# Ordering of the MoE slot-index setup on the Vector engine against the Tensor engine's transposes in PSUM banks 6 and 7

A Trainium2 kernel in raw Bass, reviewed for correctness before it was run.

## The reference

~~~python
import jax, jax.numpy as jnp
from jax import lax
import numpy as np
D_MODEL = 1024
BATCH = 1
SEQ = 256
DEPTH = 2
LRU_WIDTH = 512
LRU_BLOCKS = 8
LRU_BLOCK = LRU_WIDTH // LRU_BLOCKS
LRU_C = 8.0
CONV_WIDTH = 4
RWKV_HEADS = 8
RWKV_HEAD = 64
RWKV_WIDTH = RWKV_HEADS * RWKV_HEAD
W_LORA = 64
A_LORA = 64
G_LORA = 128
LN_X_EPS = 1e-5 * RWKV_HEAD
MLSTM_HEADS = 8
MLSTM_HEAD = 128
MLSTM_WIDTH = MLSTM_HEADS * MLSTM_HEAD
MLSTM_CHUNK = 128
D_FF = 2816
N_EXPERTS = 8
TOP_K = 2
EXPERT_BLOCK = 256
RMS_EPS = 1e-6
EVEN_IN = 2 * LRU_WIDTH + 3 * RWKV_WIDTH + W_LORA + A_LORA + G_LORA
ODD_IN = 2 * MLSTM_WIDTH + 2 * MLSTM_HEADS
kernel_name = 'hybrid_rglru_rwkv7_mlstm_moe'
def rms_norm(x, w):
    x32 = x.astype(jnp.float32)
    y = x32 * lax.rsqrt(jnp.mean(x32 * x32, axis=-1, keepdims=True) + RMS_EPS)
    return y.astype(x.dtype) * w
def causal_dwconv(x, w, b):
    y = lax.conv_general_dilated(
        x, w[:, None, :].astype(x.dtype), window_strides=(1,),
        padding=[(w.shape[0] - 1, 0)],
        dimension_numbers=('NWC', 'WIO', 'NWC'),
        feature_group_count=x.shape[-1])
    return y + b
def token_shift(x):
    return jnp.pad(x, ((0, 0), (1, 0), (0, 0)))[:, :-1]
def swiglu(x, w1, w3, w2):
    return (jax.nn.silu(x @ w1) * (x @ w3)) @ w2
def linear_recurrence(a, b):
    def combine(l, r):
        return l[0] * r[0], r[0] * l[1] + r[1]
    return lax.associative_scan(combine, (a, b), axis=1)[1]
def rg_lru(xc, gate_a_w, gate_a_b, gate_x_w, gate_x_b, lam):
    B, S, _ = xc.shape
    xb = xc.reshape(B, S, LRU_BLOCKS, LRU_BLOCK)
    r = jax.nn.sigmoid(jnp.einsum('bsgi,gij->bsgj', xb, gate_a_w).reshape(B, S, LRU_WIDTH) + gate_a_b)
    i = jax.nn.sigmoid(jnp.einsum('bsgi,gij->bsgj', xb, gate_x_w).reshape(B, S, LRU_WIDTH) + gate_x_b)
    log_a = -LRU_C * r * jax.nn.softplus(-lam)
    is_first = (jnp.arange(S) == 0)[None, :, None]
    mult = jnp.where(is_first, 1.0, jnp.sqrt(-jnp.expm1(2.0 * log_a)))
    return linear_recurrence(jnp.exp(log_a), mult * i * xc)
def rwkv7_scan(r, w, k, v, kk, a):
    B, S, H, N = r.shape
    def step(state, inp):
        r_t, w_t, k_t, v_t, kk_t, a_t = inp
        sa = jnp.einsum('bhvk,bhk->bhv', state, -kk_t)
        state = (state * w_t[:, :, None, :]
                 + sa[..., None] * (kk_t * a_t)[:, :, None, :]
                 + v_t[..., None] * k_t[:, :, None, :])
        return state, jnp.einsum('bhvk,bhk->bhv', state, r_t)
    xs = tuple(jnp.moveaxis(t, 1, 0) for t in (r, w, k, v, kk, a))
    _, y = lax.scan(step, jnp.zeros((B, H, N, N), jnp.float32), xs)
    return jnp.moveaxis(y, 0, 1)
def rwkv7_mix(p_rw, shift_mu, w0, w_up, a0, a_up, g_up, k_k, k_a, r_k, ln_x_w, ln_x_b):
    B, S, _ = p_rw.shape
    p = p_rw.astype(jnp.float32)
    p = p + shift_mu * (token_shift(p) - p)
    cuts = [RWKV_WIDTH, 2 * RWKV_WIDTH, 3 * RWKV_WIDTH, 3 * RWKV_WIDTH + W_LORA,
            3 * RWKV_WIDTH + W_LORA + A_LORA]
    r, k, v, xw, xa, xg = jnp.split(p, cuts, axis=-1)
    w_log = -jax.nn.softplus(-(w0 + jnp.tanh(xw) @ w_up)) - 0.5
    decay = jnp.exp(-jnp.exp(w_log))
    a = jax.nn.sigmoid(a0 + xa @ a_up)
    g = jax.nn.sigmoid(xg) @ g_up
    def heads(t):
        return t.reshape(B, S, RWKV_HEADS, RWKV_HEAD)
    kk = heads(k * k_k)
    kk = kk / jnp.maximum(jnp.sqrt(jnp.sum(kk * kk, axis=-1, keepdims=True)), 1e-12)
    r, k, v, decay, a = heads(r), heads(k), heads(v), heads(decay), heads(a)
    k = k * (1.0 + (a - 1.0) * k_a.reshape(RWKV_HEADS, RWKV_HEAD))
    y = rwkv7_scan(r, decay, k, v, kk, a)
    mu = jnp.mean(y, axis=-1, keepdims=True)
    var = jnp.mean(jnp.square(y - mu), axis=-1, keepdims=True)
    y = ((y - mu) * lax.rsqrt(var + LN_X_EPS)).reshape(B, S, RWKV_WIDTH) * ln_x_w + ln_x_b
    bonus = jnp.sum(r * k * r_k, axis=-1, keepdims=True) * v
    y = y + bonus.reshape(B, S, RWKV_WIDTH)
    return y * g
def mlstm_chunkwise(q, k, v, ig, logf):
    B, H, S, dk = q.shape
    dv = v.shape[-1]
    L = MLSTM_CHUNK
    nc = S // L
    q = q * (dk ** -0.5)
    def chunks(t):
        return jnp.moveaxis(t.reshape(t.shape[:2] + (nc, L) + t.shape[3:]), 2, 0)
    causal = jnp.tril(jnp.ones((L, L), dtype=bool))
    def step(carry, inp):
        C, n, m = carry
        qc, kc, vc, igc, lfc = inp
        b = jnp.cumsum(lfc, axis=-1)
        dlog = jnp.where(causal, b[..., :, None] - b[..., None, :] + igc[..., None, :], -jnp.inf)
        inter = b + m[..., None]
        m_t = jnp.maximum(inter, jnp.max(dlog, axis=-1))
        dmat = jnp.exp(dlog - m_t[..., None])
        s = jnp.einsum('bhtd,bhsd->bhts', qc, kc) * dmat
        sc = jnp.exp(inter - m_t)
        num = sc[..., None] * jnp.einsum('bhtd,bhde->bhte', qc, C) + jnp.einsum('bhts,bhse->bhte', s, vc)
        den = sc * jnp.einsum('bhtd,bhd->bht', qc, n) + jnp.sum(s, axis=-1)
        h = num / jnp.maximum(jnp.abs(den), jnp.exp(-m_t))[..., None]
        b_last = b[..., -1]
        wlog = b_last[..., None] - b + igc
        m_new = jnp.maximum(b_last + m, jnp.max(wlog, axis=-1))
        wts = jnp.exp(wlog - m_new[..., None])
        dec = jnp.exp(b_last + m - m_new)
        C = dec[..., None, None] * C + jnp.einsum('bhs,bhsd,bhse->bhde', wts, kc, vc)
        n = dec[..., None] * n + jnp.einsum('bhs,bhsd->bhd', wts, kc)
        return (C, n, m_new), h
    init = (jnp.zeros((B, H, dk, dv), jnp.float32), jnp.zeros((B, H, dk), jnp.float32),
            jnp.zeros((B, H), jnp.float32))
    _, h = lax.scan(step, init, (chunks(q), chunks(k), chunks(v), chunks(ig), chunks(logf)))
    return jnp.moveaxis(h, 0, 2).reshape(B, H, S, dv)
def moe_swiglu(xn, w_router, w1, w3, w2):
    B, S, D = xn.shape
    T = B * S
    M = T * TOP_K
    xt = xn.reshape(T, D)
    logits = (xt @ w_router).astype(jnp.float32)
    top_logit, top_idx = lax.top_k(logits, TOP_K)
    gates = jax.nn.softmax(top_logit, axis=-1)
    flat_e = top_idx.reshape(-1)
    flat_tok = jnp.repeat(jnp.arange(T, dtype=jnp.int32), TOP_K)
    order = jnp.argsort(flat_e)
    sorted_e = flat_e[order]
    sorted_tok = flat_tok[order]
    sorted_g = gates.reshape(-1)[order]
    counts = jnp.bincount(flat_e, length=N_EXPERTS)
    padded = ((counts + EXPERT_BLOCK - 1) // EXPERT_BLOCK) * EXPERT_BLOCK
    start = jnp.cumsum(counts) - counts
    pend = jnp.cumsum(padded)
    pstart = pend - padded
    dest = pstart[sorted_e] + (jnp.arange(M) - start[sorted_e])
    P = ((M + EXPERT_BLOCK - 1) // EXPERT_BLOCK + N_EXPERTS) * EXPERT_BLOCK
    nblk = P // EXPERT_BLOCK
    buf = jnp.zeros((P, D), xn.dtype).at[dest].set(xt[sorted_tok])
    blk_e = jnp.clip(jnp.searchsorted(pend, jnp.arange(nblk) * EXPERT_BLOCK, side='right'),
                     0, N_EXPERTS - 1)
    def expert_block(args):
        xb, e = args
        return swiglu(xb, w1[e], w3[e], w2[e])
    yb = lax.map(expert_block, (buf.reshape(nblk, EXPERT_BLOCK, D), blk_e))
    y_slot = yb.reshape(P, D)[dest] * sorted_g[:, None].astype(xn.dtype)
    out = jnp.zeros((T, D), xn.dtype).at[sorted_tok].add(y_slot)
    return out.reshape(B, S, D)
def even_layer(x, norm_mix, w_in, conv_w, conv_b, gate_a_w, gate_a_b, gate_x_w, gate_x_b,
               lam, shift_mu, w0, w_up, a0, a_up, g_up, k_k, k_a, r_k, ln_x_w, ln_x_b,
               w_out, norm_ffn, ffn_w1, ffn_w3, ffn_w2):
    xn = rms_norm(x, norm_mix)
    p = xn @ w_in
    lru_x = p[..., :LRU_WIDTH]
    lru_gate = p[..., LRU_WIDTH:2 * LRU_WIDTH]
    p_rw = p[..., 2 * LRU_WIDTH:]
    xc = causal_dwconv(lru_x, conv_w, conv_b).astype(jnp.float32)
    h = rg_lru(xc, gate_a_w, gate_a_b, gate_x_w, gate_x_b, lam)
    y_lru = h * jax.nn.gelu(lru_gate.astype(jnp.float32), approximate=True)
    y_rw = rwkv7_mix(p_rw, shift_mu, w0, w_up, a0, a_up, g_up, k_k, k_a, r_k, ln_x_w, ln_x_b)
    y = jnp.concatenate([y_lru, y_rw], axis=-1).astype(x.dtype)
    x = x + y @ w_out
    return x + swiglu(rms_norm(x, norm_ffn), ffn_w1, ffn_w3, ffn_w2)
def odd_layer(x, norm_mix, w_in, conv_w, conv_b, wq, wk, wv, ig_b, fg_b, mh_norm_w, w_out,
              norm_ffn, router, moe_w1, moe_w3, moe_w2):
    B, S, _ = x.shape
    xn = rms_norm(x, norm_mix)
    p = xn @ w_in
    x_m = p[..., :MLSTM_WIDTH]
    z = p[..., MLSTM_WIDTH:2 * MLSTM_WIDTH]
    ig_pre = p[..., 2 * MLSTM_WIDTH:2 * MLSTM_WIDTH + MLSTM_HEADS]
    fg_pre = p[..., 2 * MLSTM_WIDTH + MLSTM_HEADS:]
    xc = jax.nn.silu(causal_dwconv(x_m, conv_w, conv_b))
    xch = xc.reshape(B, S, MLSTM_HEADS, MLSTM_HEAD)
    q = jnp.einsum('bshi,hij->bhsj', xch, wq).astype(jnp.float32)
    k = jnp.einsum('bshi,hij->bhsj', xch, wk).astype(jnp.float32)
    v = jnp.einsum('bshi,hij->bhsj', x_m.reshape(B, S, MLSTM_HEADS, MLSTM_HEAD), wv).astype(jnp.float32)
    ig = jnp.moveaxis((ig_pre + ig_b).astype(jnp.float32), 2, 1)
    logf = jnp.moveaxis(jax.nn.log_sigmoid((fg_pre + fg_b).astype(jnp.float32)), 2, 1)
    h = jnp.moveaxis(mlstm_chunkwise(q, k, v, ig, logf), 1, 2)
    h = h * lax.rsqrt(jnp.mean(h * h, axis=-1, keepdims=True) + RMS_EPS)
    h = h.reshape(B, S, MLSTM_WIDTH) * mh_norm_w
    h = jax.nn.sigmoid(z.astype(jnp.float32)) * h
    x = x + h.astype(x.dtype) @ w_out
    return x + moe_swiglu(rms_norm(x, norm_ffn), router, moe_w1, moe_w3, moe_w2)
def setup_inputs(seed: int = 0) -> dict:
    key = jax.random.key(seed)
    ks = iter(jax.random.split(key, 64))
    D = D_MODEL
    def nrm(shape, scale):
        return scale * jax.random.normal(next(ks), shape, jnp.float32)
    def gain(n):
        return 1.0 + nrm((n,), 0.05)
    u = jax.random.uniform(next(ks), (LRU_WIDTH,), jnp.float32, 0.9, 0.999)
    base = u ** (1.0 / LRU_C)
    lam = jnp.log(base) - jnp.log1p(-base)
    return {
        'x': nrm((BATCH, SEQ, D), 1.0),
        'l0_norm_mix': gain(D),
        'l0_w_in': nrm((D, EVEN_IN), D ** -0.5),
        'l0_conv_w': nrm((CONV_WIDTH, LRU_WIDTH), CONV_WIDTH ** -0.5),
        'l0_conv_b': nrm((LRU_WIDTH,), 0.02),
        'l0_gate_a_w': nrm((LRU_BLOCKS, LRU_BLOCK, LRU_BLOCK), LRU_BLOCK ** -0.5),
        'l0_gate_a_b': nrm((LRU_WIDTH,), 0.1),
        'l0_gate_x_w': nrm((LRU_BLOCKS, LRU_BLOCK, LRU_BLOCK), LRU_BLOCK ** -0.5),
        'l0_gate_x_b': nrm((LRU_WIDTH,), 0.1),
        'l0_lru_lambda': lam,
        'l0_shift_mu': jax.random.uniform(next(ks), (EVEN_IN - 2 * LRU_WIDTH,), jnp.float32),
        'l0_w0': jnp.linspace(-6.0, 1.0, RWKV_WIDTH, dtype=jnp.float32) + nrm((RWKV_WIDTH,), 0.1),
        'l0_w_up': nrm((W_LORA, RWKV_WIDTH), 0.1),
        'l0_a0': nrm((RWKV_WIDTH,), 0.1),
        'l0_a_up': nrm((A_LORA, RWKV_WIDTH), 0.1),
        'l0_g_up': nrm((G_LORA, RWKV_WIDTH), G_LORA ** -0.5),
        'l0_k_k': 0.85 + nrm((RWKV_WIDTH,), 0.05),
        'l0_k_a': gain(RWKV_WIDTH),
        'l0_r_k': nrm((RWKV_HEADS, RWKV_HEAD), 0.1),
        'l0_ln_x_w': gain(RWKV_WIDTH),
        'l0_ln_x_b': nrm((RWKV_WIDTH,), 0.02),
        'l0_w_out': nrm((LRU_WIDTH + RWKV_WIDTH, D), (LRU_WIDTH + RWKV_WIDTH) ** -0.5),
        'l0_norm_ffn': gain(D),
        'l0_ffn_w1': nrm((D, D_FF), D ** -0.5),
        'l0_ffn_w3': nrm((D, D_FF), D ** -0.5),
        'l0_ffn_w2': nrm((D_FF, D), D_FF ** -0.5),
        'l1_norm_mix': gain(D),
        'l1_w_in': nrm((D, ODD_IN), D ** -0.5),
        'l1_conv_w': nrm((CONV_WIDTH, MLSTM_WIDTH), CONV_WIDTH ** -0.5),
        'l1_conv_b': nrm((MLSTM_WIDTH,), 0.02),
        'l1_wq': nrm((MLSTM_HEADS, MLSTM_HEAD, MLSTM_HEAD), MLSTM_HEAD ** -0.5),
        'l1_wk': nrm((MLSTM_HEADS, MLSTM_HEAD, MLSTM_HEAD), MLSTM_HEAD ** -0.5),
        'l1_wv': nrm((MLSTM_HEADS, MLSTM_HEAD, MLSTM_HEAD), MLSTM_HEAD ** -0.5),
        'l1_ig_b': nrm((MLSTM_HEADS,), 0.1),
        'l1_fg_b': jnp.linspace(3.0, 6.0, MLSTM_HEADS, dtype=jnp.float32) + nrm((MLSTM_HEADS,), 0.1),
        'l1_mh_norm_w': gain(MLSTM_WIDTH),
        'l1_w_out': nrm((MLSTM_WIDTH, D), MLSTM_WIDTH ** -0.5),
        'l1_norm_ffn': gain(D),
        'l1_router': nrm((D, N_EXPERTS), D ** -0.5),
        'l1_moe_w1': nrm((N_EXPERTS, D, D_FF), D ** -0.5),
        'l1_moe_w3': nrm((N_EXPERTS, D, D_FF), D ** -0.5),
        'l1_moe_w2': nrm((N_EXPERTS, D_FF, D), D_FF ** -0.5),
        'final_norm': gain(D),
    }
def reference(x, l0_norm_mix, l0_w_in, l0_conv_w, l0_conv_b, l0_gate_a_w, l0_gate_a_b,
              l0_gate_x_w, l0_gate_x_b, l0_lru_lambda, l0_shift_mu, l0_w0, l0_w_up, l0_a0,
              l0_a_up, l0_g_up, l0_k_k, l0_k_a, l0_r_k, l0_ln_x_w, l0_ln_x_b, l0_w_out,
              l0_norm_ffn, l0_ffn_w1, l0_ffn_w3, l0_ffn_w2,
              l1_norm_mix, l1_w_in, l1_conv_w, l1_conv_b, l1_wq, l1_wk, l1_wv, l1_ig_b,
              l1_fg_b, l1_mh_norm_w, l1_w_out, l1_norm_ffn, l1_router, l1_moe_w1,
              l1_moe_w3, l1_moe_w2, final_norm):
    layer_params = [
        (l0_norm_mix, l0_w_in, l0_conv_w, l0_conv_b, l0_gate_a_w, l0_gate_a_b, l0_gate_x_w,
         l0_gate_x_b, l0_lru_lambda, l0_shift_mu, l0_w0, l0_w_up, l0_a0, l0_a_up, l0_g_up,
         l0_k_k, l0_k_a, l0_r_k, l0_ln_x_w, l0_ln_x_b, l0_w_out, l0_norm_ffn, l0_ffn_w1,
         l0_ffn_w3, l0_ffn_w2),
        (l1_norm_mix, l1_w_in, l1_conv_w, l1_conv_b, l1_wq, l1_wk, l1_wv, l1_ig_b, l1_fg_b,
         l1_mh_norm_w, l1_w_out, l1_norm_ffn, l1_router, l1_moe_w1, l1_moe_w3, l1_moe_w2),
    ]
    for layer in range(DEPTH):
        if layer % 2 == 0:
            x = even_layer(x, *layer_params[layer])
        else:
            x = odd_layer(x, *layer_params[layer])
    return rms_norm(x, final_norm)
_drawn_inputs = setup_inputs
def setup_inputs(seed=0):
    import zlib
    import numpy as np
    out = dict(_drawn_inputs(seed))
    spreads = {}
    factors = {'l1_conv_b': 3.163, 'l1_ig_b': 64.0}
    for name, (base, spread) in spreads.items():
        noise = np.random.default_rng([zlib.crc32(name.encode()), seed]).standard_normal(out[name].shape)
        drawn = base * np.exp(spread * noise) if base else spread * noise
        out[name] = __import__('jax').numpy.asarray(drawn.astype(out[name].dtype))
    for name, factor in factors.items():
        out[name] = (out[name] * factor).astype(out[name].dtype)
    return out
~~~

## The kernel before

This version failed with a data race:

~~~text
PsumBankConflict: PSUM bank conflict (core 0): DVE READ(ps) and the earlier PE WRITE(ps) both use PSUM bank 7, partitions 0-31, and nothing orders them: the earlier instruction is PE instruction #2324 and engine DVE is only synchronized with PE instructions through #2322. Two engines may not access one 2048-byte PSUM bank within the same 32-partition quadrant at the same time, reads included and whether or not their bytes overlap (here partitions 0-127 on PE and 0-127 on DVE): the bank is one single-ported RAM per partition and the hardware does not arbitrate. On trn2 the NEFF runs to completion and NRT reports TRAINIUM_NC_ERROR_TYPE_PSUM_COLLISION (NRT_EXEC_COMPLETED_WITH_ERR, code 1004), a colliding read can return corrupted data and a colliding Activation or DVE write is mostly dropped; measured for every pairing of a PE write, an Activation read or write and a DVE read or write in one block, clean across quadrants and across banks. Order the two with a semaphore wait, or put them on different banks. (neuron-cc's scheduler fences such pairs, in a pass concourse does not run; Tile serializes the accesses to each PSUM bank.)
Prior Instruction I-7852 :  PE Matmult out=[dt.float32@ps_set+3968:[[4096, 128], [1, 128]]] in=[dt.float32@cf_set+386:[[1898, 128], [1, 128]], dt.float32@S_set+4512:[[15456, 128], [1, 128]]] start_tensor_calc=True stop_tensor_calc=True is_transpose=True tile_size=(128, 128) tile_position=(0, 0)  update:S[sgt_done]++1
[cut]
~~~

Parts that the change does not touch are left out, as marked.

~~~python
from contextlib import ExitStack
import numpy as np
import concourse.bass as bass
from concourse import mybir
ALU = mybir.AluOpType
ACT = mybir.ActivationFunctionType
AX = mybir.AxisListType
F32 = mybir.dt.float32
I32 = mybir.dt.int32
U32 = mybir.dt.uint32
U8 = mybir.dt.uint8
P = 128
T = 256
D = 1024
KD = D // P
CH = T // P
F = 2816
NF = F // P
RS = NF // 2
NPAIR = NF // 2
ND = KD // 2
NPROD = 7
STARTS = 7
P1, P6, P5, P7, P4, P2, P3 = range(1, NPROD + 1)
E = 8
HD = 64
L = 64
NC = T // L
LV = 6
DECAY = float(np.exp(-0.5))
SLOTS = 96
PASSES = -(-T // SLOTS)
HALF = F // 2
QN = HALF // 4
NB = QN // 32
STAGES = 2 * E
UNITS = STAGES * KD
PAIRED = E * NB
USLOTS = 10
OVER_SLOTS = 6
DSLOTS = 8
OVER_PAIRS = 6
GATHERS = ((0, 1), (1, 4), (4, 8))
SMALL = (1, 4, 7)
SMALL_CAP = 64
ROWS_AT, PAIR6_AT = 4, 6
ORDER = [7] + [SMALL.index(p) if p in SMALL else len(SMALL) + [q for q in range(1, E) if q not in SMALL].index(p) for p in range(1, E)]
VECS = {}
NV = 0
# ... lines 50 to 56 left out
EPS, MEAN_D, ONES, BLK, IDENT, BLKM, SU, FLOOR, IOTA, ROWS = [2 * (i > 0) + P * (i - (i > 0)) for i in range(10)]
MASKS, LOW, EYE = ROWS + P, ROWS + 2 * P, ROWS + 2 * P + (LV - 1) * L
MEANS, PICK = EYE + L, EYE + L + 32
TOK, QUARTER, EVEN, ODD = [PICK + 32 + i for i in (0, 2, 4, 5)]
RANKS, FIRST_KEY, SHORT, CAPS = [PICK + 40 + E * i for i in range(4)]
ROWS_LAST = PICK + 40 + 4 * E
NCONST = ROWS_LAST + P
# ... lines 64 to 99 left out
def hybrid_rglru_rwkv7_mlstm_moe(nc, A, out):
    ctx = ExitStack()
    with ctx:
        def sb(name, shape, dt=F32):
            return ctx.enter_context(nc.sbuf_tensor(name, shape, dt))
        def sem(name):
            return ctx.enter_context(nc.semaphore(name))
        REG = RS * D
        W = sb("W", [P, 3 * REG + D])
        RA, RB, RC = 0, REG, 2 * REG
        x = sb("x", [P, KD, T])
        xn = sb("xn", [P, KD, T])
        SN = 12900
        SLOT9, PAIR4, PAIR5, PAIR6 = 12640, 8544, 10592, 6496
        S = sb("S", [P, SLOT9 + 8 * QN])
# ... lines 115 to 119 left out
        ps = ctx.enter_context(nc.psum_tensor("ps", [P, 8, 512], F32))
# ... lines 121 to 129 left out
        WIN_BLOCKS = [(20, 2), (12, 2), (14, 2), (8, 4), (0, 4), (16, 4), (4, 4)]
# ... lines 131 to 151 left out
        AR = view(S, take(2048), "p (j c a t) -> p j c a t", j=4, c=NC, a=2, t=L)
# ... lines 153 to 166 left out
        KB = RA + 2048
# ... lines 168 to 172 left out
        XX = view(W, RA, "p (q x j t) -> p q x j t", q=4, x=2, j=4, t=L)
        NR = view(W, KB, "p (q j a t) -> p q j a t", q=4, j=4, a=2, t=L)
        RBt = view(W, KB + 2048, "p (q j t) -> p q j t", q=4, j=4, t=L)
        M = view(W, KB + 3072, "p (q j t) -> p q j t", q=4, j=4, t=L)
        Z = view(W, KB + 4096, "p (q j t) -> p q j t", q=4, j=4, t=L)
        ML = view(W, KB + 5120, "p (l q j t) -> p l q j t", l=LV - 1, q=4, j=4, t=L)
        RHS = view(W, KB + 5120, "p (c u j v) -> p c u j v", c=CH, u=2, j=4, v=HD)
# ... lines 180 to 182 left out
        ST = view(W, KB + 11264, "p (c j v) -> p c j v", c=NC - 1, j=4, v=HD)
        XB = KB + 12288
# ... lines 185 to 187 left out
        U = view(W, XB + 6144, "p (c u j v) -> p c u j v", c=CH, u=2, j=4, v=HD)
# ... lines 189 to 191 left out
        OMM = misc[:, 48:62]
        OKA = misc[:, 62:66]
        DSC = misc[:, 66:82].rearrange("p (j c) -> p j c", j=4)
# ... lines 195 to 198 left out
        TMP = RA + 20480
# ... lines 200 to 243 left out
        SG = view(S, take(E * T), "p (e t) -> p e t", e=E, t=T)
        OH = view(S, take(CH * E * SLOTS), "p (c e s) -> p c e s", c=CH, e=E, s=SLOTS)
# ... lines 246 to 251 left out
        UN = 2 * 4 * QN
# ... lines 253 to 265 left out
        LAST = UNITS - KD
# ... lines 267 to 284 left out
        m_rows = nc.dram_tensor("m_rows", (8, T), F32, kind="Internal").ap()
        x_rows = nc.dram_tensor("x_rows", (T, D), F32, kind="Internal").ap()
# ... lines 287 to 292 left out
        U_BASE, D_BASE = [4, 4, 3, 1, 1, 1, 1, 0, 0, 3], 1
# ... lines 294 to 341 left out
        count_done = sem("count_done")
        oh_done, ohg_done, sgt_done, sg_out = [sem(n) for n in ("oh_done", "ohg_done", "sgt_done", "sg_out")]
        m_u, m_silu, m_hid, m_ht, m_d, m_yout, m_sc, m_add, m_gather, m_xg = [sem(n) for n in
            ("m_u", "m_silu", "m_hid", "m_ht", "m_d", "m_yout", "m_sc", "m_add", "m_gather", "m_xg")]
# ... lines 346 to 353 left out
        ADDS = 4 * E
# ... lines 355 to 384 left out
        SQ = {"mix0": 0, "ffn0": 1, "mix1": 2, "ffn1": 3, "final": 4}
# ... lines 386 to 397 left out
        TURNS = [("project", i) for i in range(10)] + [("gate", i) for i in range(4)] + [("project", 10)]
        PAIRS = []
# ... lines 400 to 402 left out
        SHIFTED = (0, 1, 2, 3, 4, 7, 8)
        MIXAT = {8 + i: i for i in range(4)} | {12 + i: 4 + i for i in range(4)} | {16 + i: 8 + i for i in range(4)} | {20: 12, 21: 13}
# ... lines 405 to 410 left out
        TA, TB = slice(0, P), slice(P, 2 * P)
# ... lines 412 to 597 left out
        def _(pe):
# ... lines 599 to 1089 left out
            def scatter_matrices(n):
                pe.wait_ge(ohg_done, n + 1)
                if n == 0:
                    for c in range(CH):
                        ins = nc.tensor.transpose(ps[:, 7, T + c * P:T + (c + 1) * P], OHg[:, E - 1, c, :], con(IDENT))
                    ins.then_inc(sgt_done, 1)
                    return
                for i in range(4):
                    if i >= 2:
                        pe.wait_ge(sg_out, sgs(n) + i - 1)
                    for u in range(2):
                        for c in range(CH):
                            ins = nc.tensor.transpose(ps[:, 6 + i % 2, u * T + c * P:u * T + (c + 1) * P], OHg[:, 2 * i + u, c, :], con(IDENT))
                    ins.then_inc(sgt_done, 1)
            def scatter(n, e, c):
                if n == 0 and e < E - 1:
# ... lines 1106 to 1248 left out
        def _(act):
# ... lines 1250 to 1254 left out
            A_ = nc.scalar.activation
# ... lines 1256 to 1456 left out
            def scatter_matrices(n):
                for i in range(4):
                    act.wait_ge(sgt_done, sgs(n) + i + 1)
                    A_(SG[:, 2 * i:2 * i + 2, :].rearrange("p e t -> p (e t)"), ps[:, 6 + i % 2, :], ACT.Copy).then_inc(sg_out, 1)
            def gate(n, g):
# ... lines 1462 to 1530 left out
        def _(dve):
            V = nc.vector
# ... lines 1533 to 1843 left out
                dve.wait_ge(prod, prods(q, P7))
                step(V.tensor_tensor(v3, v1, r[1], ALU.add))
                step(V.tensor_tensor(x22, x22, v3, ALU.add))
                V.tensor_tensor(x22, x22, r[2], ALU.add).then_inc(u3_out, 1)
                step(V.tensor_tensor(x21, x21, v3, ALU.add))
                if d + 1 < ND:
                    down_weights(d + 1, 2)
                    down_weights(d + 1, 3)
                dve.wait_ge(prod, prods(q, P4))
                V.tensor_tensor(x21, x21, r[3], ALU.add)
                if d >= 2:
                    squares_added(2 * d - 2)
                dve.wait_ge(prod, prods(q, P2))
                V.tensor_tensor(x11, x11, r[0], ALU.add).then_inc(res_done, 1)
                scaled_tile(2 * d)
                dve.wait_ge(prod, prods(q, P3))
                V.tensor_tensor(x12, x12, r[2], ALU.add).then_inc(res_done, 1)
                scaled_tile(2 * d + 1)
            squares_added(6)
            step(V.tensor_tensor(sq1[:, 0, :], sq1[:, 0, :], sq1[:, 1, :], ALU.add), sum_done)
            inverse_root(2)
            normed(2, "l1_norm_mix", xn)
            for i in range(2):
                dve.wait_ge(p1, i + 1)
                V.tensor_tensor(xmp[:, 2 * i:2 * i + 2, 3:259], ps[:, 6 + i, :].rearrange("p (u t) -> p u t", u=2),
                                rs[:, :].unsqueeze(1).broadcast_to([P, 2, T]), ALU.mult).then_inc(xm_out, 1)
            dve.wait_ge(rows_in, 1)
            step(V.tensor_scalar(row[:, 6, :], row[:, 1, :], -1.0, 0.0, ALU.mult, ALU.max))
            log1p_exp(row[:, 2, :], row[:, 3, :], row[:, 4, :], row[:, 5, :], row[:, 6, :], 1.0, row[:, 6, :])
            for c in range(CH):
                o = slice(c * P, (c + 1) * P)
                ins = V.tensor_tensor_scan(row[:, 7, o], cf[0:8, ONES:ONES + P], row[:, 6, o], 0.0, ALU.mult, ALU.subtract)
            step(ins)
            step(V.scalar_tensor_tensor(row[:, 8, :], row[:, 0, :], gb[:, 0:1], row[:, 7, :], ALU.add, ALU.subtract))
            V.tensor_scalar(row[:, 4, 0:P], row[:, 8, 0:P], row[:, 7, P - 1:P], None, ALU.add)
            step(V.tensor_tensor_scan(row[:, 2, 0:P], row[:, 8, 0:P], row[:, 8, 0:P], 0.0, ALU.max, ALU.max))
            step(V.tensor_tensor(row[:, 9, 0:1], row[:, 2, P - 1:P], row[:, 7, P - 1:P], ALU.add))
            step(V.tensor_tensor_scan(row[:, 2, P:T], row[:, 8, P:T], row[:, 8, P:T], row[:, 9, 0:1], ALU.max, ALU.max))
            step(V.tensor_tensor(row[:, 3, :], row[:, 2, :], row[:, 7, :], ALU.add), row_m)
            dve.wait_ge(zeroed, 2)
            for j in range(8):
                dve.wait_ge(xm_out, j // 2 + 1)
                step(V.tensor_scalar(xc1[:, j, :], xmp[:, j, 3:259], col("l1_conv_w", 24 + j), None, ALU.mult))
                for w in (2, 1, 0):
                    step(V.scalar_tensor_tensor(xc1[:, j, :], xmp[:, j, w:w + T], col("l1_conv_w", 8 * w + j), xc1[:, j, :], ALU.mult, ALU.add),
                         dve_seq if w else conv1)
            def exponents(h):
                b = h % 2
                if h >= 2:
                    dve.wait_ge(exp_done, h - 1)
                for c in range(CH):
                    V.scalar_tensor_tensor(dlog[:, b, 2 * c * P:(2 * c + 1) * P], m_all[:, h, c * P:(c + 1) * P], gtok[:, c, h:h + 1], con(FLOOR),
                                           ALU.subtract, ALU.max)
                V.tensor_scalar(dlog[:, b, P:T], m_all[:, h, P:T], gtok[:, 2, h:h + 1], 0.0, ALU.subtract, ALU.max).then_inc(dlog_done, 1)
            dve.wait_ge(gtok_out, 1)
            dve.wait_ge(in_m, IM0 + 16 * 9)
            for h in range(8):
                exponents(h)
            dve.wait_ge(in_wrt, 16)
            for k in range(KD):
                ins = V.tensor_scalar(wrt[:, k, :], wrt[:, k, :], col("l1_norm_ffn", k), None, ALU.mult)
            ins.then_inc(wrt_done, 1)
            for i in range(4):
                b0 = 4 * (i % 2)
                dve.wait_ge(qkv_done, i + 1)
                V.tensor_copy(vx[:, 2 * i:2 * i + 2, :, 0:P], ps[:, b0 + 2, :].rearrange("p (h c d) -> p h c d", h=2, c=CH)).then_inc(kv_out, 1)
            def weights(h):
                dve.wait_ge(exp_done, h + 1)
                dve.wait_ge(kq_done, h + 1)
                if h >= 2:
                    dve.wait_ge(nd_done, h - 1)
                V.tensor_tensor(sT[:, h % 2, :], decay[h], ps[:, h % 3, 0:T + P], ALU.mult).then_inc(sT_done, 1)
            def denominators(i):
                hs = slice(2 * i, 2 * i + 2)
                dve.wait_ge(nd_out, 2 * i + 2)
                step(V.scalar_tensor_tensor(rden[:, hs, :], hr[:, hs, :, P], -1.0, hr[:, hs, :, P], ALU.mult, ALU.max))
                step(V.tensor_tensor(rden[:, hs, :], rden[:, hs, :], gtok[:, 3:5, hs].rearrange("p c h -> p h c"), ALU.max))
                step(V.reciprocal(rden[:, hs, :], rden[:, hs, :]), rden_done)
            def normalised(i):
                hs = slice(2 * i, 2 * i + 2)
                dve.wait_ge(rms_done, i + 1)
                step(V.reciprocal(root_h[:, hs, :], root_h[:, hs, :]))
                step(V.tensor_tensor(scl[:, hs, :], rden[:, hs, :], root_h[:, hs, :], ALU.mult))
                for h in (2 * i, 2 * i + 1):
                    for c in range(CH):
                        ins = V.tensor_scalar(yt[:, h, c, :], hr[:, h, c, 0:P], scl[:, h, c:c + 1], None, ALU.mult)
                    ins.then_inc(yt_done, 1)
            def gated(h):
                dve.wait_ge(ytr_done, h + 1)
                V.scalar_tensor_tensor(xn[:, h, :], ps[:, 4 + (h + 2) % 4, 0:T], col("l1_mh_norm_w", h), zs[:, h, :], ALU.mult, ALU.mult).then_inc(y1_done, 1)
            dve.wait_ge(z_out, 4)
            for h in range(8):
                weights(h)
                if h in (2, 4, 6):
                    denominators(h // 2 - 1)
                if h == 6:
                    normalised(0)
            gated(0)
            gated(1)
            denominators(3)
            normalised(1)
            gated(2)
            gated(3)
            normalised(2)
            gated(4)
            gated(5)
            normalised(3)
            gated(6)
            gated(7)
            residual(16, wo_done, lambda d: 4 + d + 1)
            dve.wait_ge(mean_done, 4)
            V.tensor_copy(parts, ps[:, 0, 0:T]).then_inc(parts_out, 1)
            dve.wait_ge(lg_done, 1)
            logits = [ps[:, 1, 16 * c:16 * c + 8] for c in range(CH)]
            iota8 = cf[:, IOTA:IOTA + 8]
            for c in range(CH):
                ins = V.max(rt[:, 2 + c, :], logits[c])
            step(ins)
            for c in range(CH):
                ins = V.max_index(idx[:, c, :], rt[:, 2 + c, :], logits[c])
            step(ins)
            step(V.tensor_copy(rt[:, 4:6, :], idx[:, :, :]))
            for c in range(CH):
                ins = V.tensor_scalar(rt[:, 12 + c, :], iota8, rt[:, 4 + c, 0:1], None, ALU.is_equal)
            step(ins)
            for c in range(CH):
                ins = V.scalar_tensor_tensor(rt[:, 12 + c, :], iota8, rt[:, 4 + c, 1:2], rt[:, 12 + c, :], ALU.is_equal, ALU.add)
            step(ins, sel_done)
            V.tensor_copy(rt[:, 6, 4:6], ps[:, 1, 8:32:16]).then_inc(ms_out, 1)
            V.tensor_scalar(rt[:, 14:16, :], rt[:, 12:14, :], 10000.0, -10000.0, ALU.mult, ALU.add)
            dve.wait_ge(root_done, 4)
            step(V.reciprocal(rt[:, 6, 4:6], rt[:, 6, 4:6]))
            dve.wait_ge(pos_done, 1)
            step(V.tensor_tensor(rt[:, 14:16, :], rt[:, 14:16, :], ps[:, 0, 16:32].rearrange("p (c e) -> p c e", c=CH), ALU.add))
            def gather_matrices(es, scaled):
                for e in es:
                    for c in range(CH):
                        if scaled:
                            ins = V.tensor_scalar(OH[:, c, e, :], con(IOTA, n=SLOTS), rt[:, 14 + c, e:e + 1], rt[:, 6, 4 + c:5 + c], ALU.is_equal, ALU.mult)
                        else:
                            ins = V.tensor_scalar(OH[:, c, e, :], con(IOTA, n=SLOTS), rt[:, 14 + c, e:e + 1], None, ALU.is_equal)
                ins.then_inc(oh_done, 1)
            def row_matrices(es):
                for e in es:
                    for c in range(CH):
                        ins = V.tensor_scalar(OH[:, c, e, :], con(IOTA, n=SLOTS), rt[:, 14 + c, e:e + 1], con(TOK + c, n=1), ALU.is_equal, ALU.mult)
                return ins
            def scatter_rows(es, order):
                for e in es:
                    for c in range(CH):
                        ins = V.tensor_scalar(OHg[:, e, c, :], con(order), rt[:, 14 + c, e:e + 1], rt[:, 8 + c, e:e + 1], ALU.is_equal, ALU.mult)
                ins.then_inc(ohg_done, 1)
            gather_matrices(range(0, 1), True)
            def across(v):
                return v.unsqueeze(1).broadcast_to([P, E, E])
            V.tensor_copy(old4[:, 0:2, :], rt[:, 14:16, :])
            V.tensor_copy(old4[:, 3, :], iota8)
            dve.wait_ge(count_done, 1)
            step(V.tensor_copy(old4[:, 2, :], ps[:, 4, 0:8]), count_out)
            step(V.scalar_tensor_tensor(key, old4[:, 2, :], float(E), con(FIRST_KEY, n=E), ALU.mult, ALU.add))
            step(V.tensor_tensor(less, across(key), key.unsqueeze(2).broadcast_to([P, E, E]), ALU.is_lt))
            step(V.reduce_sum(rank, less, AX.X))
            step(V.tensor_tensor(perm, across(rank), con(RANKS, n=E).unsqueeze(2).broadcast_to([P, E, E]), ALU.is_equal))
            V.tensor_tensor(less, perm.rearrange("p a e -> p e a"), across(iota8), ALU.mult)
            for a in range(4):
                ins = V.tensor_tensor(moved[:, a], perm, across(old4[:, a, :]), ALU.mult)
            step(ins)
            V.reduce_sum(place, less, AX.X)
            step(V.reduce_sum(new4, moved, AX.X))
            V.tensor_copy(chosen_expert[0:1, :], new4[0:1, 3, :])
            step(V.tensor_tensor(new4[:, 2, :], new4[:, 2, :], con(CAPS, n=E), ALU.subtract))
            step(V.reduce_max(rt[:, 6, 2:3], new4[:, 2, :], AX.X))
            step(V.tensor_scalar(rt[:, 6, 3:4], rt[:, 6, 2:3], 0.0, None, ALU.is_gt))
            V.tensor_copy(flag[0:1, 0:1], rt[0:1, 6, 3:4]).then_inc(flag_done, 1)
            step(V.tensor_scalar(old4[:, 0:2, :], new4[:, 0:2, :], 31.5, None, ALU.is_gt))
            step(V.tensor_tensor(old4[:, 0:2, :], old4[:, 0:2, :], con(SHORT, n=E).unsqueeze(1).broadcast_to([P, CH, E]), ALU.mult))
            step(V.tensor_tensor(rt[:, 14:16, :], new4[:, 0:2, :], old4[:, 0:2, :], ALU.add))
            for c in range(CH):
                for k in range(2):
                    ins = V.tensor_scalar(chosen[:, c, k, :], iota8, rt[:, 4 + c, k:k + 1], None, ALU.is_equal)
            step(ins)
            step(V.tensor_tensor(chosen, chosen, place.unsqueeze(1).unsqueeze(1).broadcast_to([P, CH, 2, E]), ALU.mult))
            step(V.reduce_sum(rt[:, 4:6, 0:2], chosen, AX.X))
            step(V.tensor_tensor(rt[:, 6, 0:2], rt[:, 2:4, 1], rt[:, 2:4, 0], ALU.subtract))
            step(V.tensor_tensor(rt[:, 6, 0:2], rt[:, 6, 0:2], rt[:, 6, 4:6], ALU.mult), rt_exp_in)
            dve.wait_ge(rt_exp, 1)
            step(V.tensor_scalar(rt[:, 7, 0:2], rt[:, 6, 0:2], 1.0, None, ALU.add))
            step(V.reciprocal(rt[:, 7, 0:2], rt[:, 7, 0:2]))
            step(V.tensor_tensor(rt[:, 7, 2:4], rt[:, 7, 0:2], rt[:, 6, 0:2], ALU.mult))
            for c in range(CH):
                V.tensor_scalar(rt[:, 8 + c, :], iota8, rt[:, 4 + c, 0:1], rt[:, 7, c:c + 1], ALU.is_equal, ALU.mult)
                ins = V.tensor_scalar(rt[:, 10 + c, :], iota8, rt[:, 4 + c, 1:2], rt[:, 7, 2 + c:3 + c], ALU.is_equal, ALU.mult)
            step(ins)
            step(V.tensor_tensor(rt[:, 8:10, :], rt[:, 8:10, :], rt[:, 10:12, :], ALU.add))
            scatter_rows(range(E - 1, E), ROWS_LAST)
            row_matrices(range(1, E))
            dve.wait_ge(m_gather, 4)
            row_matrices(range(0, 1)).then_inc(oh_done, 1)
            def slots():
                dve.wait_ge(rr_done, RR0 + 1)
                V.tensor_tensor(rowsel[:, 0:16, :], ps[:, 6, :].rearrange("p (b s) -> p b s", s=32),
                                con(PICK, n=32).unsqueeze(1).broadcast_to([P, 16, 32]), ALU.mult)
                step(V.tensor_tensor(rowsel[:, 16:24, :], ps[:, 7, 0:T].rearrange("p (b s) -> p b s", s=32),
                                     con(PICK, n=32).unsqueeze(1).broadcast_to([P, 8, 32]), ALU.mult))
                step(V.reduce_sum(vrow, rowsel, AX.X))
                vr = vrow.rearrange("p (e b) -> p e b", b=3)
                step(V.tensor_scalar(v6, vr[:, :, 0], con(EVEN, n=1), None, ALU.mult))
                for c in range(CH):
                    for odd in range(2):
                        ins = V.tensor_scalar(token_of[1 + odd][:, c, :], vr[:, :, 1], con((EVEN, ODD)[odd], n=1), None, ALU.mult)
                step(ins)
                step(V.scalar_tensor_tensor(v6, vr[:, :, 2], con(ODD, n=1), v6, ALU.mult, ALU.add))
                for c in range(CH):
                    V.tensor_scalar(token_of[0][:, c, :], v6, -1.0 - P * c, None, ALU.add)
                    for odd in range(2):
                        V.tensor_scalar(token_of[1 + odd][:, c, :], token_of[1 + odd][:, c, :], -1.0 - P * c, None, ALU.add)
                step(V.tensor_scalar(tok4, vrow, 0.0, 8.0 * T, ALU.is_equal, ALU.mult))
                step(V.tensor_scalar(vrow, vrow, 4.0, con(QUARTER, n=1), ALU.mult, ALU.add))
                V.tensor_tensor(gidx[:, :], tok4, vrow, ALU.add)
                dve.wait_ge(sgt_done, 1)
                dve.wait_ge(pool_io, 16 * CH)
                V.tensor_copy(SG[:, E - 2, :], ps[:, 7, T:2 * T]).then_inc(sg_out, 1)
                V.memset(landed, 0.0).then_inc(ix_done, 1)
            def slots_of(e):
                for a in range(1 if e in SMALL else 3):
                    for c in range(CH):
                        ins = V.tensor_scalar(slot_sel[a][:, c * P:(c + 1) * P], con(IOTA), token_of[a][:, c, e:e + 1], None, ALU.is_equal)
                ins.then_inc(sel_made, 1)
            def scattered(e, c):
                for i in range(2):
                    o = slice(512 * i, 512 * (i + 1))
                    dve.wait_ge(m_sc, adds(0, e) + 2 * c + i + 1)
                    V.scalar_tensor_tensor(xtok[:, c, o], ps[:, 6 + i, :], rt[:, 8 + c, e:e + 1], xtok[:, c, o], ALU.mult, ALU.add).then_inc(m_add, 1)
            def gathered(e):
                dve.wait_ge(g_in, gins(e))
                for b in tiles(0, 2 * e):
                    ins = V.transpose(turned[:, T * b:T * (b + 1)], landed[:, T * b:T * (b + 1)])
                step(ins)
                V.memset(landed, 0.0)
                w0 = VECS["moe_norm"]
                for b in tiles(0, 2 * e):
                    ins = V.tensor_tensor(xg[:, (e + 1) % 2, :, 32 * b:32 * b + 32], turned[:, T * b:T * (b + 1)].rearrange("p (k s) -> p k s", k=KD),
                                          vec[:, w0:w0 + KD].unsqueeze(2).broadcast_to([P, KD, 32]), ALU.mult)
                ins.then_inc(xg_done, 1)
            def add(n, e, c):
                dve.wait_ge(m_sc, adds(n, e) + c + 1)
                V.tensor_tensor(xtok[:, c, :], xtok[:, c, :], ps[:, 2 * c:2 * c + 2, :].rearrange("p b n -> p (b n)"), ALU.add).then_inc(m_add, 1)
            def add_half(first, c, i, done):
                dve.wait_ge(m_sc, first + 2 * c + i + 1)
                return V.tensor_tensor(xtok[:, c, 512 * i:512 * (i + 1)], xtok[:, c, 512 * i:512 * (i + 1)], ps[:, 2 * c + i, :], ALU.add).then_inc(done, 1)
            def last_out(n):
                dve.wait_ge(m_d, NB * E * (n + 1))
                for i in range(2):
                    V.tensor_copy(ye[64:128, 512 * i:512 * (i + 1)], ps[64 * i:64 * i + 64, 7, :]).then_inc(y_half, 1)
            def hidden(n, g):
                e, h = divmod(g, 2)
                for j, t in enumerate(tiles(n, g)):
                    i = hids(n, g) + j
                    dve.wait_ge(m_silu, i + 1)
                    if i:
                        dve.wait_ge(m_ht, i)
                    V.tensor_tensor(hid, sil[:, i % 2, :], ps[:, 2 * t + 1, 0:QN], ALU.mult).then_inc(m_hid, 1)
                    dve.wait_ge(m_hid, i + 1)
                    if t == 0:
                        if g == 0:
                            dve.wait_ge(sgt_done, sgs(n + 1))
                        if g >= 2:
                            dve.wait_ge(m_d, NB * (E * n + e - 1) + (NB if h else 6))
                    V.transpose(hidT[:, h, t, :], hid).then_inc(m_ht, 1)
            def experts(n):
                if n == 0:
                    slots()
                hidden(n, 0)
                if n == 0:
                    gathered(1)
                hidden(n, 1)
                if n == 0:
                    gathered(2)
                for e in range(E):
                    if e < E - 1:
                        if n == 0:
                            slots_of(e)
                        hidden(n, 2 * e + 2)
                        for c in range(CH) if n == 0 else ():
                            scattered(e, c)
                        hidden(n, 2 * e + 3)
                        if n == 0 and e + 3 < E:
                            gathered(e + 3)
                        if n:
                            for c in range(CH):
                                add(n, e, c)
                if n:
                    last_out(n)
            def added(n):
                for c, i in ((0, 0), (0, 1), (1, 0), (1, 1)):
                    add_half(adds(n, E - 1), c, i, m_add)
                dve.wait_ge(m_add, adds(n + 1, 0))
            dve.wait_ge(flag_done, 1)
            over = dve.value_load(flag[0:1, 0:1], min_val=0, max_val=1)
            experts(0)
            with dve.If(over != 0):
                dve.wait_ge(xs_done, XS0 + CH)
                for turn in range(1, PASSES):
                    added(turn - 1)
                    V.tensor_scalar(rt[:, 14:16, :], rt[:, 14:16, :], -float(SLOTS), None, ALU.add).then_inc(pos_shifted, 1)
                    dve.wait_ge(pos_shifted, PS0 + turn)
                    gather_matrices(range(0, 1), False)
                    gather_matrices(range(1, E), False)
                    scatter_rows(range(E), ROWS)
                    experts(turn)
                dve.wait_ge(m_sc, adds(PASSES, 0))
                dve.wait_ge(in_wf, WF0 + 32)
            def scaled(c, i):
                o = slice(512 * i, 512 * (i + 1))
                V.scalar_tensor_tensor(xtok[:, c, o], xtok[:, c, o], frec[:, c:c + 1], wrow[:, o], ALU.mult, ALU.mult).then_inc(xn_done, 1)
            def total(c):
                dve.wait_ge(sq_done, 4 * KD + 2 * c + 2)
                V.tensor_tensor(ftot[:, c:c + 1], fsum[:, 2 * c:2 * c + 1], fsum[:, 2 * c + 1:2 * c + 2], ALU.add).then_inc(sum_done, 1)
            def inverse(c):
                dve.wait_ge(root_done, 5 + c)
                step(V.reciprocal(frec[:, c:c + 1], frec[:, c:c + 1]))
            for c, i in ((0, 0), (0, 1), (1, 0)):
                add_half(adds(0, E - 1), c, i, xn_done)
            total(0)
            add_half(adds(0, E - 1), 1, 1, xn_done)
            dve.wait_ge(in_wf, WF0 + 16)
            inverse(0)
            scaled(0, 0)
            total(1)
            scaled(0, 1)
            inverse(1)
            scaled(1, 0)
            scaled(1, 1)
def inputs_of(i):
    def a(name):
        return np.asarray(i[name])
    o = {}
    o["xT"] = np.ascontiguousarray(a("x")[0].T)
    vecs = np.zeros((P, NV), np.float32)
    for name, at in VECS.items():
        if name == "moe_norm":
            v = a("l1_norm_ffn").reshape(P, KD)
        else:
            v = a(name).reshape(-1, P).T
        vecs[:, at:at + v.shape[1]] = v
    o["vecs"] = vecs
    small = np.zeros((P, 4, 4, P), np.float32)
    for g, name in enumerate(("l0_gate_a_w", "l0_gate_x_w")):
        w = a(name).reshape(4, 2, HD, HD)
        for u in range(2):
            small[HD * u:HD * u + HD, g, :, HD * u:HD * u + HD] = w[:, u].transpose(1, 0, 2)
    small[0:HD, 2] = a("l0_w_up").reshape(HD, 4, P)
    small[HD:, 2] = a("l0_a_up").reshape(HD, 4, P)
    small[:, 3] = a("l0_g_up").reshape(P, 4, P)
    o["small0"] = small.reshape(P, 2048)
    o["wqkv"] = np.ascontiguousarray(np.stack([a("l1_wq"), a("l1_wk"), a("l1_wv")]).transpose(2, 0, 1, 3)).reshape(P, 3 * D)
    wgt = np.zeros((P, KD, 40), np.float32)
    wgt[:, :, 0:8] = a("l1_w_in")[:, 2 * D + 8:].reshape(KD, P, 8).transpose(1, 0, 2)
    wgt[:, :, 32:40] = a("l1_w_in")[:, 2 * D:2 * D + 8].reshape(KD, P, 8).transpose(1, 0, 2)
    o["wgt"] = wgt.reshape(P, KD * 40)
    wrt = np.zeros((P, KD, 32), np.float32)
    wrt[:, :, 0:E] = a("l1_router").reshape(KD, P, E).transpose(1, 0, 2)
    o["wrt"] = wrt.reshape(P, KD * 32)
    o["wf"] = a("final_norm").reshape(1, D)
    o["gb"] = np.ascontiguousarray(np.stack([a("l1_ig_b"), a("l1_fg_b")], 1))
    for name in ("l0_w_in", "l0_w_out", "l1_w_in", "l1_w_out"):
        o[name] = np.ascontiguousarray(a(name))
    w13 = np.stack([a("l0_ffn_w1"), a("l0_ffn_w3")]).reshape(2, KD, P, NPAIR, 2 * P)
    o["ffn13"] = np.ascontiguousarray(w13.transpose(3, 2, 0, 1, 4)).reshape(NPAIR * P, 2 * KD * 2 * P)
    o["ffn2"] = np.ascontiguousarray(a("l0_ffn_w2").reshape(NPAIR, 2, P, ND, 2 * P).transpose(3, 2, 1, 0, 4)).reshape(ND * P, 2 * NPAIR * 2 * P)
    def by_rows(w):
        rows = [w[e].reshape(KD, P, 4, 2, QN) if e < GATHERS[0][1] else w[e].reshape(P, KD, 4, 2, QN).transpose(1, 0, 2, 3, 4) for e in range(E)]
        return np.stack(rows).transpose(0, 4, 1, 2, 3, 5)
    w13 = np.stack([by_rows(a(name)) for name in ("l1_moe_w1", "l1_moe_w3")], 4)
    o["moe13"] = np.ascontiguousarray(w13).reshape(UNITS * P, 8 * QN)
    w2 = a("l1_moe_w2").reshape(E, 4, 2, NB, 32, D).transpose(0, 2, 3, 1, 4, 5)
    o["moe2"] = np.ascontiguousarray(w2.reshape(PAIRED, 2, P, D).transpose(0, 2, 1, 3)).reshape(PAIRED * P, 2 * D)
    o["cf"], o["lm"] = constants()
    return o
def kernel(**inputs):
    import concourse.bacc as bacc
    from concourse.bass_utils import run_bass_kernel_spmd
    nc = bacc.Bacc("TRN2", target_bir_lowering=False, num_devices=1, dynamic_dma_scratch_size=2048)
    arrays = {f"in_{k}": v for k, v in inputs_of(inputs).items()}
    A = {k[3:]: nc.dram_tensor(k, v.shape, mybir.dt.from_np(v.dtype), kind="ExternalInput").ap() for k, v in arrays.items()}
    out = nc.dram_tensor("out", (T, D), F32, kind="ExternalOutput").ap()
    hybrid_rglru_rwkv7_mlstm_moe(nc, A, out)
    r = run_bass_kernel_spmd(nc, [arrays], core_ids=[0])
    return np.ascontiguousarray(r.results[0]["out"]).reshape(1, T, D)
~~~

## The change

`slots()` turns the broadcast slot-to-token rows that the Tensor engine leaves in PSUM banks 6 and 7 into gather indices and scatter selectors. The same bank 7 also receives the transposed scatter matrix of the last expert, in its upper 256 columns. The change makes the Vector engine wait for those transposes before it reads the rows, so the two engines no longer use bank 7 at the same time.

~~~diff
--- before.py
+++ after.py
@@ -2040,8 +2040,9 @@
             dve.wait_ge(m_gather, 4)
             row_matrices(range(0, 1)).then_inc(oh_done, 1)
             def slots():
                 dve.wait_ge(rr_done, RR0 + 1)
+                dve.wait_ge(sgt_done, 1)
                 V.tensor_tensor(rowsel[:, 0:16, :], ps[:, 6, :].rearrange("p (b s) -> p b s", s=32),
                                 con(PICK, n=32).unsqueeze(1).broadcast_to([P, 16, 32]), ALU.mult)
                 step(V.tensor_tensor(rowsel[:, 16:24, :], ps[:, 7, 0:T].rearrange("p (b s) -> p b s", s=32),
                                      con(PICK, n=32).unsqueeze(1).broadcast_to([P, 8, 32]), ALU.mult))
~~~

## The check

The check is the build for the chip, then a run in the instruction-level simulator with its race detector on. The run must end, and the outputs must be finite and agree with the reference within bounds. The ways it can end:

A. it passes
B. a data race: two accesses to the same memory (SBUF, PSUM or DRAM) that nothing orders, a PSUM bank conflict among them
C. a semaphore race: a wait that different increments can meet, or an increment or clear that is not ordered with a wait and can change what the wait sees
D. deadlock or hang: instructions wait on each other for ever, whether the build finds the cycle, the simulator stops, or the run times out
E. NaN or inf turns up in an output or on the way
F. wrong values: finite, but they differ from the reference by more than the check allows
G. a read of memory that was never written or still holds another tile's data, or an access out of bounds
H. the build refuses the kernel: no space, an operand or instruction that the hardware rules do not allow, or a check of the builder such as low-precision accumulation
I. the chip stops the program with an error

## The review, before the run

**The reported conflict.** The prior instruction writes `ps_set+3968`. That is 7·512 + 256 + 128, so it is the c = 1 transpose of `scatter_matrices(0)`, and it carries `sgt_done`++. The two transposes wait only for `ohg_done` ≥ 1, which the Vector engine raises in `scatter_rows(range(E - 1, E), ROWS_LAST)`, before `slots()`.

Vector reads of bank 7 that precede that increment are therefore ordered. The SG copy already sat behind `dve.wait_ge(sgt_done, 1)`. The only Vector read of bank 7 left between is `ps[:, 7, 0:T]` into `rowsel[:, 16:24, :]`. The columns are disjoint, but the Trainium skill's PSUM page counts bank and 32-partition quadrant, not address, so this was a real collision.

**Does the wait cover it?** `ins.then_inc(sgt_done, 1)` is on the second transpose, #2324, and Tensor matmuls complete in order. Value 1 therefore covers both transposes and the row matmuls before them. The new wait stands before both the bank 6 and the bank 7 reads.

**Deadlock.** Transpose #2324 needs `ohg_done` = 1, raised earlier in the Vector stream.
- The message shows #2324 had already executed when the bank 7 read ran.
- The only Vector instruction of `slots()` before that read is the bank 6 `tensor_tensor`, which has no increment.
- Up to #2324 the Tensor engine therefore cannot depend on anything the new wait holds back.

**Counts on `sgt_done`.** In pass 0 the `n == 0` branch adds 1 and returns. `slots()` now waits for 1 twice, the second time redundantly. Pass 0's `hidden` waits `sgs(1)`, which should be 1. Later passes add 4 each, matched by the Scalar engine's `sgs(n) + i + 1`. Only Tensor instructions in the visible code raise the semaphore, and nothing visible clears it, so no new semaphore race appears.

**Data in bank 7.** The transposes now always run before the row read. Their start flag clears written-bits over the whole bank but leaves data alone. They write columns 256–511 and the rows sit in 0–255. Nothing visible accumulates into those rows afterwards, so the read sees the finished product.

**Next writer of banks 6 and 7.** Up-projections for three 32-slot tiles use banks 0–5 (`ps[:, 2 * t + 1, 0:QN]`, t ≤ 2). A down-projection needs `hidT`, whose `m_ht` comes from `hidden`, after `slots()` in Vector order. That also orders the SG copy's read of bank 7. `scattered` then waits `m_sc` per half and returns `m_add`. The Tensor side of that handshake is in a cut part.

**Earlier readers of banks 0 and 4.** The position read (`ps[:, 0, 16:32]`) and the count read (`ps[:, 4, 0:8]`) precede `ohg_done`, which the Tensor engine awaits before the transposes.

**Other buffers.**
- `SG[:, E - 2, :]` is written after `pool_io` ≥ 32, as before.
- `gidx` is written before the `landed` memset that raises `ix_done`, on one in-order engine.
- `slot_sel` is rewritten for e + 1 only after `scattered(e, 1)` has seen all four `m_sc` steps of e.

**Shapes and values.** 16 + 8 blocks of 32 give 768 columns, or E × 3 blocks, matching `vrow`'s `(e b)` split. Empty slots give token −1, which matches no column, and a gather index pushed up by 8·T. The change touches no arithmetic.

**Least trusted place.** Everything after `slots()` has not been shown to run in this version, because the detector stopped there. The weakest part is the bank 6/7 traffic of pass 0: down-projection, copy-out, scatter, and the last expert's SG path with `ROWS_LAST`. Its Tensor and Scalar halves are mostly not visible. A second bank conflict or a layout slip there would be the likeliest failure, but no visible line points to one.

Chances: A 0.71, B 0.12, C 0.02, D 0.03, E 0.01, F 0.07, G 0.02, H 0.01, I 0.01.

Forecast: A.

## The result

The version passed the check. It also gave the right result on a Trainium2 chip.

## Why

The earlier run, which lacks only the added line, decides what that line is worth. The detector stopped that version on a Vector read of `ps` in bank 7 against a Tensor write at `ps_set+3968`. That offset is 7·512 + 256 + 128, the c = 1 transpose in the `n == 0` branch of `scatter_matrices`. Later passes write the same offset for odd `i` with `u` = 1, but a wait for 1 inside `slots()`, which runs in pass 0 alone, could not have ordered those. The `sgt_done` update printed with the instruction agrees, since `ins.then_inc(sgt_done, 1)` follows the loop over c.

**The bank 7 read.** The Vector engine knew the Tensor stream only through #2322, and the write was #2324. `dve.wait_ge(rr_done, RR0 + 1)`, whose Tensor side is left out, therefore reached no further than #2322. The read must be `ps[:, 7, 0:T]` for `rowsel[:, 16:24, :]`, because the later copy into `SG` already stood behind `dve.wait_ge(sgt_done, 1)`. Columns 0–255 and 256–511 do not overlap, but the rule is per bank and 32-partition quadrant. The new `dve.wait_ge(sgt_done, 1)` comes before both row reads and takes its value from #2324 itself. Matmuls complete in order, so it covers both transposes.

**Why the wait ends.** In code order the Vector engine raises `ohg_done` in `scatter_rows(range(E - 1, E), ROWS_LAST)`, then enters `slots()`. The transposes ask only for `pe.wait_ge(ohg_done, n + 1)`, which is 1. In the failed run #2324 came before the read. The only compute instruction of `slots()` ahead of that read is the bank 6 `tensor_tensor`, which signals nothing. Nothing that leads to #2324 can wait on what the new line holds back.

**The count.** Pass 0 adds one to `sgt_done`, then returns. A wait for 2 would hang. The next increment belongs to a later pass and needs `ohg_done` = 2, which the Vector engine raises inside the `If`, after `experts(0)`, where it would still be waiting. An increment on the c = 0 transpose alone would leave #2324 unordered again. Neither slip was run.

**The rows survive the transposes.** The transposes now always precede the read. They write `T + c * P` onwards, so columns 0–255 keep the row product. The Trainium skill's PSUM page states that a start flag clears written-bits over the bank, not data. Dropping the `T +` would put the scatter matrix over the rows, and the row read would get the wrong data; not run.

**Later use of bank 7.** The new wait adds no ordering after `slots()`, since the older `dve.wait_ge(sgt_done, 1)` already stood inside it. The pass shows that the down-projection, scatter and last-expert traffic in banks 6 and 7 held in this run. In the printed part, `scattered` waits on `m_sc` and answers with `m_add`.

**Not settled.** The Tensor and Scalar halves of that later traffic are mostly left out, so their ordering rests on the pass rather than on printed lines. Nothing shown says whether the overflow branch `dve.If(over != 0)` was taken. The earlier tool message is cut, so the reading instruction is identified by elimination. No chip run of the earlier version is shown.

## On a chip

This version also gave the right result on a Trainium2 chip, so the values are not left open for that run. A simulator pass alone leaves open a chip timing in which two engines meet in a bank through an ordering the detector did not exercise, such as an overflow pass, if it was not taken; for the bank 7 pair the order comes from a semaphore wait and does not depend on timing. The wait rests on the code, and the cost of a collision on the tool message and the PSUM page.

## The review in hindsight

The forecast was right. Two steps decided it. The first decoded `ps_set+3968` into bank 7, column 384, the c = 1 transpose, and found its increment: "Value 1 therefore covers both transposes and the row matmuls before them." The second closed the deadlock question from the failed run: #2324 had come before the read, and the one Vector instruction ahead of that read in `slots()` "has no increment".

The review also noticed that the wait fixes the order as transposes first, and checked that they leave columns 0–255 alone. It placed its remaining doubt in the bank 6/7 traffic after `slots()`, which the stopped run had not shown to work. That was the right place to doubt, and the pass closed it for the inputs that were run.

## What to carry to other kernels

When a wait is added to separate two engines on one PSUM bank, decode the reported address to the exact instruction and check that the awaited semaphore is raised by that instruction, by a later compute instruction or a drain of the same engine, or by an engine that had itself waited for one of these; an increment on a trailing nop is not by itself a completion signal. Then show that the producer needs nothing from beyond the new wait, and that the awaited value is reached in this pass and not only in a later one. Disjoint columns of a bank are no protection, but once the order is fixed they are what keeps the other data intact; check also that no accumulation in the other columns of the same quadrants is still open, since a start flag clears the written-bits of the whole bank in every 32-partition quadrant that the matmul writes.
